# A change to a kernel

A Trainium2 kernel in Tile for eight cores. Each change is traced through the code before it is run; then its result is given, and at the end why.

## The inputs

From the reference program:

~~~python
D_MODEL = 1024
BATCH = 1
SEQ = 128
DEPTH = 2
DEC_BATCH = 1
DEC_SEQ = 512
PAST_LEN = 256
GRID_W = 64
MIX_WIDTH = D_MODEL
ATT_WIDTH = MIX_WIDTH // 2
CONV_WIDTH = MIX_WIDTH - ATT_WIDTH
N_ATT_HEADS = 4
V_HEAD_DIM = ATT_WIDTH // N_ATT_HEADS
QK_HEAD_DIM = V_HEAD_DIM // 2
N_CONV_GROUPS = 8
CONV_K = 3
ROPE_BASE = 10000.0
D_FF = 2816
N_EXPERTS = 8
TOP_K = 2
D_FF_EXPERT = 1408
N_DENSE = (DEPTH + 1) // 2
N_MOE = DEPTH // 2
N_MOD = 6
Q_BLOCK = 128
NORM_EPS = 1e-6
IN_COLS = 3 * ATT_WIDTH + 3 * CONV_WIDTH
kernel_name = 'hybrid_diffattn_shortconv_prefix_dit_step'
_drawn_inputs = setup_float32
def setup_float32(seed: int = 0) -> dict:
    key = jax.random.key(0)
    ks = jax.random.split(key, 21)
    f32 = jnp.float32
    def nrm(k, shape, s):
        return jax.random.normal(k, shape, f32) * s
    return {
        'x_prompt': nrm(ks[0], (BATCH, SEQ, D_MODEL), 1.0),
        'x_sample': nrm(ks[1], (DEC_BATCH, DEC_SEQ, D_MODEL), 1.0),
        'cache_k': nrm(ks[2], (DEC_BATCH, DEPTH, PAST_LEN, N_ATT_HEADS, 2, QK_HEAD_DIM), 1.0),
        'cache_v': nrm(ks[3], (DEC_BATCH, DEPTH, PAST_LEN, N_ATT_HEADS, V_HEAD_DIM), 1.0),
        'c': nrm(ks[4], (DEC_BATCH, D_MODEL), 1.0),
        'c_ctx': nrm(ks[5], (D_MODEL,), 1.0),
        'w_ada': nrm(ks[6], (DEPTH, D_MODEL, N_MOD * D_MODEL), 0.5 * D_MODEL ** -0.5),
        'b_ada': nrm(ks[7], (DEPTH, N_MOD * D_MODEL), 0.01),
        'norm_mix_g': 1.0 + nrm(ks[8], (DEPTH, D_MODEL), 0.02),
        'norm_ffn_g': 1.0 + nrm(ks[9], (DEPTH, D_MODEL), 0.02),
        'w_in': nrm(ks[10], (DEPTH, D_MODEL, IN_COLS), D_MODEL ** -0.5),
        'lambda_qk': nrm(ks[11], (DEPTH, 4, QK_HEAD_DIM), 0.1),
        'subln_g': 1.0 + nrm(ks[12], (DEPTH, V_HEAD_DIM), 0.02),
        'conv_w': nrm(ks[13], (DEPTH, CONV_K, CONV_WIDTH), CONV_K ** -0.5),
        'w_out': nrm(ks[14], (DEPTH, MIX_WIDTH, D_MODEL), MIX_WIDTH ** -0.5),
        'w_gu_dense': nrm(ks[15], (N_DENSE, D_MODEL, 2 * D_FF), D_MODEL ** -0.5),
        'w_down_dense': nrm(ks[16], (N_DENSE, D_FF, D_MODEL), D_FF ** -0.5),
        'w_router': nrm(ks[17], (N_MOE, D_MODEL, N_EXPERTS), D_MODEL ** -0.5),
        'w_gu_moe': nrm(ks[18], (N_MOE, N_EXPERTS, D_MODEL, 2 * D_FF_EXPERT), D_MODEL ** -0.5),
        'w_down_moe': nrm(ks[19], (N_MOE, N_EXPERTS, D_FF_EXPERT, D_MODEL), D_FF_EXPERT ** -0.5),
        'final_g': 1.0 + nrm(ks[20], (D_MODEL,), 0.02),
    }
def setup_float32(seed=0):
    import zlib
    import numpy as np
    out = dict(_drawn_inputs(seed))
    spreads = {}
    factors = {'norm_mix_g': 2.804,
     'norm_ffn_g': 3.576,
     'subln_g': 24.885,
     'final_g': 8.812,
     'cache_k': 8.0,
     'cache_v': 8.0}
    for name, (base, spread) in spreads.items():
        noise = np.random.default_rng([zlib.crc32(name.encode()), seed]).standard_normal(out[name].shape)
        drawn = base * np.exp(spread * noise) if base else spread * noise
        out[name] = __import__('jax').numpy.asarray(drawn.astype(out[name].dtype))
    for name, factor in factors.items():
        out[name] = (out[name] * factor).astype(out[name].dtype)
    return out
def setup_inputs():
    return {k: jnp.asarray(v).astype(jnp.bfloat16) for k, v in setup_float32(0).items()}
~~~

## The kernel

This version passes the check below. Parts that the changes do not touch are left out, as marked.

~~~python
import math
import numpy as np
import concourse.bass as bass
import concourse.tile as tile
from concourse import mybir
from concourse.libnrt import PhysicalAddress
from concourse.replica_groups import get_dma_mask_from_physical, logical_to_physical_core_id
AF = mybir.ActivationFunctionType
ALU = mybir.AluOpType
AX = mybir.AxisListType
BF = mybir.dt.bfloat16
F16 = mybir.dt.float16
F32 = mybir.dt.float32
I32 = mybir.dt.int32
GROUPS = [list(range(8))]
ALL = ("core_a", "core_b", "hbm")
EPS = 1e-6
CAP = 32
REST = 48
def input_shard_spec():
    return {
        "x_prompt": (None, ALL, None),
        "x_sample": (None, ALL, None),
        "c": (None, ALL),
        "c_ctx": (ALL,),
        "w_ada": (None, ALL, None),
        "w_down_dense": (None, ALL, None),
        "w_gu_moe": (None, ALL, None, None),
        "w_down_moe": (None, ALL, None, None),
    }
def _consts():
# ... lines 32 to 43 left out
    c16[:, 384:640] = np.tile(np.arange(1, 33), 8)[None, :]
    c16[:, 640:1024] = np.tile(np.arange(33, 81), 8)[None, :]
# ... lines 46 to 49 left out
    for d in range(64):
        ang[d] = (row if d < 32 else col) * freqs[d % 16]
    cs = np.zeros((128, 1024), np.float32)
    cs[0:64, 0:512] = np.cos(ang) * 0.125
# ... lines 54 to 57 left out
def kernel(tc, ins, outs):
    from contextlib import ExitStack
    es = ExitStack()
    with es:
        es.enter_context(tc.manual_schedule())
        _body(tc, ins, outs, es, ExitStack)
def _body(tc, ins, outs, es, ExitStack):
    nc = tc.nc
    V, S, T = nc.vector, nc.scalar, nc.tensor
    y_p, y_s, new_k, new_v = outs
    c16_np, cs_np = _consts()
    c16_d = nc.inline_tensor(c16_np, name="c16")
    cs_d = nc.inline_tensor(cs_np, name="cs")
    arena = es.enter_context(tc.sbuf_pool(name="arena", bufs=1))
    st = es.enter_context(tc.sbuf_pool(name="st", bufs=1))
    wk = es.enter_context(tc.sbuf_pool(name="wk", bufs=2))
    early = ExitStack()
    wp = early.enter_context(tc.sbuf_pool(name="wp", bufs=1))
    mx = early.enter_context(tc.sbuf_pool(name="mx", bufs=1))
    big = es.enter_context(tc.psum_pool(name="big", bufs=2))
    sml = [es.enter_context(tc.psum_pool(name=f"sml{i}", bufs=1)) for i in range(4)]
    turn = [0]
    def pair(dt=F32, n=1024):
        return big.tile([128, n], dt, name="pair", tag="pair")
    def sbank(dt=F32, n=512, i=None):
        if i is None:
            i = turn[0] % 4
        turn[0] = i + 1
        return sml[i].tile([128, n], dt, name="sbank", tag="sbank")
    dma = nc.sync.dma_start
    SYNC = mybir.DependencyInfo(mybir.DependencyClass.Sync, mybir.DependencyReason.DATA)
    flight = []
    gates = []
    lim = [2.6]
    def load(out, in_, slow=False):
        d = dma(out=out, in_=in_)
        n = 2
        for s in out.shape:
            n *= s
        t = n / (180e3 if slow else 330e3)
        for g in gates:
            tc.add_manual_dep(d.ins, g.ins.name, SYNC, reason="paced load")
        gates.clear()
        acc = t
        for e, et in reversed(flight):
            acc += et
            if acc > lim[0]:
                tc.add_manual_dep(d.ins, e.ins.name, SYNC, reason="paced load")
                break
        flight.append((d, t))
        return d
    c16 = st.tile([128, 1024], F16, name="c16t")
    crow = wp.tile([2, 128], BF, name="crow")
    dma(out=crow[0:1, :], in_=ins["c_ctx"][:].unsqueeze(0))
    dma(out=crow[1:2, :], in_=ins["c"][:, :])
    ada = arena.tile([128, 2, 6144], BF, name="ada", offset=0)
    load(ada[:, 0, 0:2048], ins["w_ada"][0, :, 0:2048])
    dma(out=c16[:, 0:128], in_=c16_d[:, 0:128])
    xr = arena.tile([80, 1024], BF, name="xr", offset=61440)
    vrow = wp.tile([34, 128], BF, name="vrow")
    brow = wp.tile([96, 128], BF, name="brow")
    adma = nc.scalar.dma_start
    S.preload_act_table_set("natural_log_exp_and_others")
    adma(out=xr[16:80, :], in_=ins["x_sample"][0])
    adma(out=xr[0:16, :], in_=ins["x_prompt"][0])
    pid = nc.sync.partition_id()
    hd = nc.sync.snap(pid // 2) if hasattr(nc.sync, "snap") else pid // 2
    win = [arena.tile([128, 8, 512], BF, name="win0", offset=24576), wp.tile([128, 8, 512], BF, name="win1")]
    ck = wp.tile([128, 2, 2, 64], BF, name="ck")
    cv = wp.tile([128, 2, 2, 128], BF, name="cv")
    def win_piece(l, j):
        src = ins["w_in"][l].rearrange("(k p) c -> p k c", p=128)
        if j < 6:
            o = (0, 512, 1024, 2048, 2560, 1536)[j]
            load(win[l][:, :, j * 64:(j + 1) * 64], src[:, :, bass.ds(pid * 64 + o, 64)], True)
        else:
            load(win[l][:, :, 384:512], src[:, :, bass.ds(hd * 128 + 1024, 128)], True)
    def load_ctx(l):
        load(ck[:, l], ins["cache_k"][0, l].rearrange("(t p) h s d -> p t (h s d)", p=128)[:, :, bass.ds(pid * 64, 64)], True)
        load(cv[:, l], ins["cache_v"][0, l].rearrange("(t p) h d -> p t (h d)", p=128)[:, :, bass.ds(hd * 128, 128)], True)
    cw_row = wp.tile([6, 64], BF, name="cw_row")
    dma(out=cw_row[:], in_=ins["conv_w"][:, :, :].rearrange("l j c -> (l j) c")[:, bass.ds(pid * 64, 64)])
    lq = wp.tile([128, 512], BF, name="lq")
    cs = wp.tile([128, 1024], F32, name="cst")
    lim[0] = 100.0
    win_piece(0, 0)
    def loads_first(gate):
        gates.append(gate)
        win_piece(0, 1)
        gates.append(gate)
        load(ck[:, 0], ins["cache_k"][0, 0].rearrange("(t p) h s d -> p t (h s d)", p=128)[:, :, bass.ds(pid * 64, 64)], True)
        for q in range(2):
            gates.append(gate)
            load(cs[:, q * 512:q * 512 + 512], cs_d[:, q * 512:q * 512 + 512])
    wr = st.tile([128, 8, 8], BF, name="wr")
    def loads_start(gate):
        dma(out=c16[:, 128:384], in_=c16_d[:, 128:384])
        lim[0] = 4.8
        gates.append(gate)
        win_piece(0, 3)
        win_piece(0, 4)
        win_piece(0, 6)
        load(cv[:, 0], ins["cache_v"][0, 0].rearrange("(t p) h d -> p t (h d)", p=128)[:, :, bass.ds(hd * 128, 128)], True)
        dma(out=lq[:], in_=ins["lambda_qk"][:, :, :].rearrange("l j d -> (l j d)").unsqueeze(0).to_broadcast([128, 512]))
        win_piece(0, 5)
        dma(out=c16[:, 384:1024], in_=c16_d[:, 384:1024])
        dma(out=wr[:], in_=ins["w_router"][0].rearrange("(k p) e -> p k e", p=128))
    wout = [arena.tile([128, 8, 1024], BF, name="wo0", offset=45056), wp.tile([128, 8, 1024], BF, name="wo1")]
    def load_wout(l):
        src = ins["w_out"][l].rearrange("(k p) c -> p k c", p=128)
        for q in (2, 3, 0, 1):
            load(wout[l][:, q * 2:q * 2 + 2, :], src[:, q * 2:q * 2 + 2, :])
    gu = wp.tile([128, 8, 704], BF, name="gu")
    wd = wp.tile([128, 3, 1024], BF, name="wd")
    def loads_mixer0(gate):
        gates.append(gate)
        for q in range(2):
            load(ada[:, 0, 2048 + q * 2048:4096 + q * 2048], ins["w_ada"][0, :, 2048 + q * 2048:4096 + q * 2048])
        load_wout(0)
        gsrc = ins["w_gu_dense"][0].rearrange("(k p) c -> p k c", p=128)
        load_gu(0, 2)
    def load_gu(q0, q1, gate=None):
        if gate:
            gates.append(gate)
        gsrc = ins["w_gu_dense"][0].rearrange("(k p) c -> p k c", p=128)
        for q in range(q0, q1):
            k = slice(q * 2, q * 2 + 2)
            load(gu[:, k, 0:352], gsrc[:, k, bass.ds(pid * 352, 352)])
            load(gu[:, k, 352:704], gsrc[:, k, bass.ds(pid * 352 + 2816, 352)])
    mg = []
    def loads_dense(gate):
        gates.append(gate)
        load(wd[:, 0:2, :], ins["w_down_dense"][0, 0:256, :].rearrange("(k p) c -> p k c", p=128))
        load(wd[0:96, 2, :], ins["w_down_dense"][0, 256:352, :])
        for q in range(3):
            load(ada[:, 1, q * 2048:2048 + q * 2048], ins["w_ada"][1, :, q * 2048:2048 + q * 2048])
        for j in (0, 1, 6, 3, 4, 5):
            win_piece(1, j)
        load_ctx(1)
        load_wout(1)
    def load_mg(k0, k1, gate):
        gates.append(gate)
        for k in range(k0, k1):
            t_ = arena.tile([128, 2816], BF, name=f"mg{k}", offset=k * 5632)
            load(t_[:, 0:1408], ins["w_gu_moe"][0, 0, k * 128:(k + 1) * 128, 0:1408])
            load(t_[:, 1408:2816], ins["w_gu_moe"][0, 0, k * 128:(k + 1) * 128, 1408:2816])
            mg.append(t_)
    mdh = []
    def load_md(gate):
        gates.append(gate)
        md = arena.tile([128, 11, 1024], BF, name="md", offset=45056)
        mdh.append(md)
        src = ins["w_down_moe"][0, 0].rearrange("(k p) c -> p k c", p=128)
        for a, b in ((0, 2), (2, 4), (4, 6), (6, 8), (8, 10), (10, 11)):
            load(md[:, a:b, :], src[:, a:b, :])
    id16 = c16[:, 0:128]
    perm16 = c16[:, 128:256]
    tri16 = c16[:, 256:384]
    idbf = st.tile([128, 128], BF, name="idbf")
    id2 = st.tile([2, 2], BF, name="id2")
    V.memset(id2[:, 0:1], 0.0)
    V.memset(id2[0:1, 0:1], 1.0)
    V.memset(id2[:, 1:2], 1.0)
    V.memset(id2[0:1, 1:2], 0.0)
    ones_bf = st.tile([128, 128], BF, name="ones_bf")
    V.memset(ones_bf[:], 1.0)
    ones16 = st.tile([128, 128], F16, name="ones16")
    V.memset(ones16[:], 1.0)
    epst = st.tile([128, 1], F32, name="epst")
    V.memset(epst[:], EPS)
    up = wp.tile([64, 2 + 128], F16, name="up")
    us = wp.tile([64, 2 + 512], F16, name="us")
    V.memset(up[:], 0.0)
    V.memset(us[:], 0.0)
    id32 = st.tile([128, 128], F32, name="id32")
    junk = st.tile([128, 512], F16, name="junk")
    V.memset(junk[:], 0.0)
    def warm(n):
        ps = sbank()
        for _ in range(n):
            T.matmul(ps[:], lhsT=junk[:, 0:128], rhs=junk[:], start=True, stop=True)
    ps = sbank(BF, 1024)
    T.transpose(ps[:, 0:2], crow[:], id2[:])
    cT = st.tile([128, 2], F32, name="cT")
    V.tensor_copy(out=cT[:], in_=ps[:, 0:2])
    sgm = st.tile([128, 2], F32, name="sgm")
    S.activation(out=sgm[:], in_=cT[:], func=AF.Exp, scale=-1.0)
    adma(out=brow[:], in_=ins["b_ada"][:, :].rearrange("l (t p) -> (l t) p", p=128))
    adma(out=vrow[0:16, :], in_=ins["norm_mix_g"][:, :].rearrange("l (t p) -> (l t) p", p=128))
    adma(out=vrow[16:32, :], in_=ins["norm_ffn_g"][:, :].rearrange("l (t p) -> (l t) p", p=128))
    adma(out=vrow[32:34, :], in_=ins["subln_g"][:, :])
    V.tensor_scalar(out=sgm[:], in0=sgm[:], scalar1=1.0, scalar2=None, op0=ALU.add)
    V.reciprocal(out=sgm[:], in_=sgm[:])
    sc16 = st.tile([128, 2], F16, name="sc16")
    V.tensor_tensor(out=sc16[:], in0=cT[:], in1=sgm[:], op=ALU.mult)
    V.tensor_copy(out=idbf[:], in_=id16)
    nc.gpsimd.tensor_copy(out=id32[:], in_=id16)
    modp = wp.tile([128, 192], F32, name="modp")
    modg = [arena.tile([128, 8, 32], F32, name="modg0", offset=63488),
            wp.tile([128, 8, 64], F32, name="modg1"), wp.tile([128, 8, 96], F32, name="modg2")]
    mods = st.tile([128, 96, 2], F32, name="mods")
    MR = ((0, 16), (16, 48), (48, 96))
    def exchange(dsts, srcs, patterns, kind="repeat", outs_=None):
        with tc.collective(replica_groups=GROUPS, shared_outs=outs_ or dsts, sems=len(dsts)) as cc:
            incs = [cc.remote_dma_broadcast_einops(d, s, remote_sem=cc.sems[i], **{kind: p})
                    for i, (d, s, p) in enumerate(zip(dsts, srcs, patterns))]
            for i, d in enumerate(dsts):
                cc.wait_inc(cc.sems[i], incs[i], acquire=[d])
    def mod_mms(i):
        t0, t1 = MR[i]
        ps = pair() if i == 1 else sbank()
        for t in range(t0, t1):
            l, tt = t // 48, t % 48
            T.matmul(ps[:, 2 * t:2 * t + 2], lhsT=ada[:, l, tt * 128:(tt + 1) * 128], rhs=sc16[:], start=True, stop=True)
        return ps
    def mod_copy(i, ps):
        t0, t1 = MR[i]
        return V.tensor_copy(out=modp[:, 2 * t0:2 * t1], in_=ps[:, 2 * t0:2 * t1])
    def mod_part(i):
        d = mod_copy(i, mod_mms(i))
        mod_send(i)
        return d
    def mod_send(i, cc=None):
        t0, t1 = MR[i]
        if cc is None:
            exchange([modg[i][:]], [modp[:, 2 * t0:2 * t1]], ["R p f -> S p R f"])
        else:
            inc = cc.remote_dma_broadcast_einops(modg[i][:], modp[:, 2 * t0:2 * t1], remote_sem=cc.sems[2], repeat="R p f -> S p R f")
            cc.wait_inc(cc.sems[2], inc, acquire=[modg[i][:]])
    def mod_fin(i):
        t0, t1 = MR[i]
        n = t1 - t0
        V.tensor_reduce(out=mods[:, t0:t1, :].rearrange("p t c -> p (t c)"),
                        in_=modg[i][:].rearrange("p r f -> p f r"), axis=AX.X, op=ALU.add)
        V.tensor_tensor(out=mods[:, t0:t1, :], in0=mods[:, t0:t1, :],
                        in1=bT[:, t0:t1].unsqueeze(2).to_broadcast([128, n, 2]), op=ALU.add)
    loads_first(mod_part(0))
    xT = st.tile([128, 8, 80], F32, name="xT")
    ps = pair(BF, 2048)
    for k in range(8):
        T.transpose(ps[:, k * 80:(k + 1) * 80], xr[:, k * 128:(k + 1) * 128], idbf[0:80, 0:80])
    T.transpose(ps[:, 1024:1024 + 34], vrow[:], idbf[0:34, 0:34])
    T.transpose(ps[:, 1152:1152 + 96], brow[:], idbf[0:96, 0:96])
    S.activation(out=xT[:].rearrange("p k t -> p (k t)"), in_=ps[:, 0:640], func=AF.Copy)
    vT = st.tile([128, 34], F32, name="vT")
    V.tensor_copy(out=vT[:], in_=ps[:, 1024:1058])
    bT = st.tile([128, 96], F32, name="bT")
    V.tensor_copy(out=bT[:], in_=ps[:, 1152:1248])
    A = st.tile([128, 4, 8, 5], F32, name="A")
    m5 = st.tile([128, 8, 8, 5], F32, name="m5")
    def bc(ap, n):
        sh = list(ap.shape)
        return ap.to_broadcast(sh[:-1] + [n])
    def make_A(i, l, m, goff):
        src = mods[:, l * 48 + m * 8:l * 48 + m * 8 + 8, :]
        gv = vT[:, goff:goff + 8].unsqueeze(2)
        for a_, b_, c_ in ((0, 1, 0), (1, 5, 1)):
            V.scalar_tensor_tensor(out=A[:, i, :, a_:b_], in0=bc(src[:, :, c_:c_ + 1], b_ - a_), scalar=1.0, in1=bc(gv, b_ - a_), op0=ALU.add, op1=ALU.mult)
    def make_m5(i, l, m):
        src = mods[:, l * 48 + m * 8:l * 48 + m * 8 + 8, :]
        for a_, b_, c_ in ((0, 1, 0), (1, 5, 1)):
            V.tensor_copy(out=m5[:, i, :, a_:b_], in_=bc(src[:, :, c_:c_ + 1], b_ - a_))
    def g5(ap):
        return ap.unsqueeze(3).to_broadcast([128, ap.shape[1], 5, 16])
    def t5(ap):
        return ap.rearrange("p k (g t) -> p k g t", g=5)
    def mod(l, m):
        return mods[:, l * 48 + m * 8:l * 48 + m * 8 + 8, :]
    CR = ((0, 16, 0), (16, 80, 1))
    sqt = {}
    def square_half(half):
        ms = slice(half * 4, half * 4 + 4)
        sq = wk.tile([128, 320], BF, name="sq", tag=f"sq{half}")
        S.activation(out=sq[:], in_=xT[:, ms, :].rearrange("p k t -> p (k t)"), func=AF.Square)
        sqt[half] = sq
    def rstd(parts, scale):
        ps = sbank()
        n = parts[0].shape[-1]
        for i, p in enumerate(parts):
            T.matmul(ps[:, 0:n], lhsT=ones_bf[:], rhs=p, start=(i == 0), stop=(i == len(parts) - 1))
        rs = wk.tile([128, 320], F32, name="rs", tag="rs")
        S.activation(out=rs[:, 0:n], in_=ps[:, 0:n], func=AF.Ln, scale=scale, bias=epst[:])
        S.activation(out=rs[:, 0:n], in_=rs[:, 0:n], func=AF.Exp, scale=-0.5)
        return rs
    def stat_parts():
        return [sqt[h][:, k * 80:(k + 1) * 80] for h in range(2) for k in range(4)]
    KP = (slice(0, 2), slice(2, 5), slice(5, 8))
    def norm_mod(i, B, after=None):
        xa = wk.tile([128, 8, 80], F32, name="xa", tag="xa")
        V.tensor_tensor(out=t5(xa[:]), in0=t5(xT[:]), in1=g5(A[:, i]), op=ALU.mult)
        rs = rstd(stat_parts(), 1.0 / 1024)
        h = wk.tile([128, 8, 80], F16, name="h", tag="h")
        last = None
        pieces = [(ms, V) for ms in KP] if i < 3 else [(slice(0, 3), V), (slice(3, 6), V), (slice(6, 8), nc.gpsimd)]
        for ms, E in pieces:
            n = ms.stop - ms.start
# ... lines 354 to 358 left out
    hA = st.tile([128, 5120], F16, name="hA")
    hsA = hA[:, 0:4096].rearrange("p (k f) -> p k f", k=8)
    hpA = hA[:, 4096:5120].rearrange("p (k f) -> p k f", k=8)
    def gather_h(h):
        hsv = hsA.rearrange("p k (r f) -> p k r f", r=8)
        hpv = hpA.rearrange("p k (r f) -> p k r f", r=8)
        pt = "R p k f -> S p k R f"
        exchange([hsv[:, k] for k in KP] + [hpv], [h[:, k, 16:80] for k in KP] + [h[:, :, 0:16]], [pt] * 4)
    def resid(half, mv, g):
        ms = slice(half * 4, half * 4 + 4)
        tm = wk.tile([128, 4, 80], F32, name="tm", tag="tm")
        V.tensor_tensor(out=t5(tm[:]), in0=t5(mv), in1=g5(m5[:, g, ms]), op=ALU.mult)
        eng = V if half else nc.gpsimd
        eng.tensor_tensor(out=xT[:, ms, :], in0=xT[:, ms, :], in1=tm[:], op=ALU.add)
    lam = st.tile([128, 2], F32, name="lam")
    gsub = st.tile([128, 2], F32, name="gsub")
    cwT = wp.tile([64, 6], F32, name="cwT")
    dg = wp.tile([64, 6, 64], F16, name="dg")
    kT = [wp.tile([64, 768], F16, name=f"kT{l}") for l in range(2)]
    LI = [0.8 - 0.6 * math.exp(-0.3 * l) for l in range(2)]
    def small_prep():
        ps = sbank(BF, 1024)
        T.transpose(ps[0:64, 512:518], cw_row[:], idbf[0:6, 0:6])
        for t in range(2):
            T.transpose(ps[0:64, t * 128:(t + 1) * 128], ck[:, 0, t, :], idbf[:])
        V.tensor_copy(out=kT[0][:, 0:256], in_=ps[0:64, 0:256])
        V.tensor_copy(out=cwT[:], in_=ps[0:64, 512:518])
        for j in range(6):
            V.tensor_scalar(out=dg[:, j, :], in0=c16[0:64, 0:64], scalar1=cwT[:, j:j + 1], scalar2=None, op0=ALU.mult)
    def lam_prep():
        P = nc.gpsimd
        lt = wp.tile([128, 4, 64], F32, name="lt")
        lqv = lq[:].rearrange("p (a two d) -> p a two d", two=2, d=64)
        P.tensor_tensor(out=lt[:], in0=lqv[:, :, 0, :], in1=lqv[:, :, 1, :], op=ALU.mult)
        le = st.tile([128, 4], F32, name="le")
# ... lines 394 to 402 left out
    def prep_k1():
        ps = sbank(BF, 1024)
        for t in range(2):
            T.transpose(ps[0:64, t * 128:(t + 1) * 128], ck[:, 1, t, :], idbf[:])
        V.tensor_copy(out=kT[1][:, 0:256], in_=ps[0:64, 0:256])
    kvo = st.tile([128, 2, 192], BF, name="kvo")
    convr = wp.tile([64, 8, 80], F16, name="convr")
    attr = wp.tile([128, 8, 80], F16, name="attr")
    def norm_rows(pe, z, n):
        V.reciprocal(out=z[:], in_=z[:])
        V.tensor_scalar(out=pe[:, 0:n], in0=pe[:, 0:n], scalar1=z[:], scalar2=None, op0=ALU.mult)
    def rows_T(pe, n, i):
        pt = sbank(F16, 1024, i)
        for j in range(n // 128):
            T.transpose(pt[:, j * 128:(j + 1) * 128], pe[:, j * 128:(j + 1) * 128], id16)
        return pt
    def mixer(l, h, hook=None, hook2=None, pre=None, mid=None):
        gather_h(h)
        outs_ = [attr[:], convr[:]] + ([modg[1][:]] if mid else [])
        with tc.collective(replica_groups=GROUPS, shared_outs=outs_, sems=3) as cc:
            mixer_body(l, cc, hook, hook2, pre, mid)
    def mixer_body(l, cc, hook, hook2, pre, mid):
        w = win[l]
        if pre:
            pre()
        warm(8)
        qks = sbank(i=0)
        def proj(dst, c0, n, src, ks=range(8)):
            mms = [T.matmul(dst, lhsT=w[:, k, c0:c0 + n], rhs=src[:, k, :], start=(k == 0), stop=(k == 7)) for k in ks]
            return mms[0]
        gx = sbank(i=1)
        for i, kp_ in enumerate(KP):
            ks = range(kp_.start, kp_.stop)
# ... lines 436 to 440 left out
        u1 = mx.tile([128, 512], F16, name="u1", tag="u1")
        u2 = mx.tile([128, 512], F16, name="u2", tag="u2")
        V.tensor_tensor(out=u1[:], in0=qks[:], in1=cs[:, 0:512], op=ALU.mult)
        V.tensor_tensor(out=u2[:], in0=qks[:], in1=cs[:, 512:1024], op=ALU.mult)
        ro = sbank(i=2)
        T.matmul(ro[:], lhsT=id16, rhs=u1[:], start=True, stop=False)
        T.matmul(ro[:], lhsT=perm16, rhs=u2[:], start=False, stop=True)
        proj(gx[:], 192, 128, hsA, range(3 if l else 0, 8))
        qs = mx.tile([64, 512], F16, name="qs", tag="qs")
        qp = mx.tile([64, 128], F16, name="qp", tag="qp")
        kp = mx.tile([64, 128], F16, name="kp", tag="kp")
        v16 = mx.tile([128, 640], F16, name="v16", tag="v16")
        xs = mx.tile([64, 640], F16, name="xs", tag="xs")
        S.activation(out=qs[:], in_=ro[0:64, :], func=AF.Copy)
        V.tensor_copy(out=kT[l][:, 256:768], in_=ro[64:128, :])
        def score(t):
            s1 = pair()
            T.matmul(s1[:, 0:512], lhsT=qs[:, t * 128:(t + 1) * 128], rhs=kT[l][:, 0:512], start=True, stop=True)
            T.matmul(s1[:, 512:768], lhsT=qs[:, t * 128:(t + 1) * 128], rhs=kT[l][:, 512:768], start=True, stop=True)
            return s1
        PT = mx.tile([128, 6, 512], F16, name="PT", tag="PT")
        PTp = mx.tile([128, 128], F16, name="PTp", tag="PTp")
        def put(eng, pt, t):
            dst, src = PT[:, :, t * 128:(t + 1) * 128], pt[:, 0:768].rearrange("p (j q) -> p j q", q=128)
            if eng is S:
                S.activation(out=dst, in_=src, func=AF.Copy)
            else:
                V.tensor_copy(out=dst, in_=src)
        def row_max(sc, n):
            nm = wk.tile([128, 1], F32, name="nm", tag="nm", bufs=4)
            V.tensor_reduce(out=nm[:], in_=sc, axis=AX.X, op=ALU.max, negate=True)
            return nm
        def row_exp(sc, nm, n):
            pe = mx.tile([128, 768], F16, name="pe", tag="pe", bufs=4)
            z = wk.tile([128, 1], F32, name="z", tag="z", bufs=4)
            S.activation(out=pe[:, 0:n], in_=sc, func=AF.Exp, bias=nm[:], accum_out=z[:])
            return pe, z
        vs_ = sbank(i=3)
        def vals(t):
            for k in range(8):
                T.matmul(vs_[:, t * 128:(t + 1) * 128], lhsT=hsA[:, k, t * 128:(t + 1) * 128], rhs=w[:, k, 384:512], start=(k == 0), stop=(k == 7))
# ... lines 482 to 484 left out
        s0, s1 = score(0), score(1)
        pr = sbank(i=0)
        proj(pr[:, 0:128], 0, 128, hpA)
        nm0 = row_max(s0[:, 0:768], 768)
        p2 = sbank(i=1)
        proj(p2[:, 0:128], 192, 128, hpA)
        proj(p2[0:64, 128:256], 320, 64, hpA)
        gbs = mx.tile([64, 640], F16, name="gbs", tag="gbs")
# ... lines 493 to 502 left out
        vals(1)
        T.matmul(pr[:, 384:512], lhsT=qp[:], rhs=kp[:], start=True, stop=True)
        nmp = row_max(pr[:, 384:512], 128)
        V.tensor_tensor(out=up[:, 1:129], in0=p2[0:64, 0:128], in1=xs[:, 512:640], op=ALU.mult)
# ... lines 507 to 519 left out
        for k in range(8):
            T.matmul(pr[:, 128:256], lhsT=hpA[:, k, :], rhs=w[:, k, 384:512], start=(k == 0), stop=(k == 7))
        T.matmul(pr[:, 256:320], lhsT=kp[:], rhs=c16[0:64, 0:64], start=True, stop=True)
        put(V, pt1, 1)
        S.activation(out=v16[:, 0:512], in_=vs_[:], func=AF.Copy)
# ... lines 525 to 534 left out
        V.tensor_copy(out=kvo[:, l, :], in_=pr[:, 128:320])
        po = [sbank(i=2), sbank(i=1)]
        def pv(t):
            op = po[t // 2][:, (t % 2) * 128:(t % 2) * 128 + 128]
            for j in range(6):
                lhs = cv[:, l, j, :] if j < 2 else v16[:, (j - 2) * 128:(j - 1) * 128]
                T.matmul(op, lhsT=lhs, rhs=PT[:, j, t * 128:(t + 1) * 128], start=(j == 0), stop=(j == 5))
        ato = mx.tile([128, 8, 80], F16, name="ato", tag="ato")
        pv(0)
        pv(1)
        T.matmul(po[0][:, 256:384], lhsT=v16[:, 512:640], rhs=PTp[:], start=True, stop=True)
        S.activation(out=ato[:, 0:4, 16:80], in_=po[0][:, 0:256].rearrange("p (r f) -> p r f", r=4), func=AF.Copy)
        S.activation(out=ato[:, :, 0:16], func=AF.Copy, in_=po[0][:, 256:384].rearrange("p (r f) -> p r f", r=8))
        pv(2)
        pv(3)
        V.tensor_copy(out=ato[:, 4:8, 16:80], in_=po[1][:, 0:256].rearrange("p (r f) -> p r f", r=4))
        gb = sbank(i=3)
        proj(gb[0:64, :], 320, 64, hsA)
        pcv = pair()
        cvo = mx.tile([64, 8, 80], F16, name="cvo", tag="cvo")
        o = mx.tile([128, 320], F32, name="o", tag="o")
        o16 = mx.tile([128, 320], F16, name="o16", tag="o16")
        conv2 = mx.tile([128, 4, 80], F16, name="conv2", tag="conv2")
        if True:
# ... lines 559 to 563 left out
            for q in range(2):
                oq = o[:, q * 160:(q + 1) * 160]
                od = V.scalar_tensor_tensor(out=oq.rearrange("p (h t) -> p h t", h=2), in0=attr[:, 4 * q + 1:4 * q + 4:2, :], scalar=lam[:, l:l + 1], in1=attr[:, 4 * q:4 * q + 3:2, :], op0=ALU.mult, op1=ALU.add)
                sq = wk.tile([128, 320], BF, name="sqo", tag=f"sq{q}")
                S.activation(out=sq[:, 0:160], in_=oq, func=AF.Square)
                sqs.append(sq)
            V.tensor_copy(out=gbs[:, 0:512], in_=gb[0:64, :])
            for j in range(3):
# ... lines 572 to 578 left out
            cc.wait_inc(cc.sems[1], i1, acquire=[convr[:]])
            warm(2)
            for q in range(2):
                V.scalar_tensor_tensor(out=o16[:, q * 160:(q + 1) * 160], in0=o[:, q * 160:(q + 1) * 160], scalar=gsub[:, l:l + 1], in1=r2s[q][:, 0:160], op0=ALU.mult, op1=ALU.mult)
# ... lines 583 to 587 left out
            if mid:
                mid[3]()
        warm(3)
        wo = wout[l]
        pw = [sbank(), sbank()]
        off = lambda m: (m % 4) * 80
        for hp in range(2):
            for m in range(8):
                for hh in (2 * hp, 2 * hp + 1):
                    T.matmul(pw[m // 4][:, off(m):off(m) + 80], lhsT=wo[:, hh, m * 128:(m + 1) * 128], rhs=o16[:, hh * 80:(hh + 1) * 80], start=(hh == 0 and m % 4 == 0), stop=False)
        for m in range(8):
            for r in range(4):
                T.matmul(pw[m // 4][:, off(m):off(m) + 80], lhsT=wo[:, 4 + r, m * 128:(m + 1) * 128], rhs=conv2[:, r, :], start=False, stop=(r == 3 and m % 4 == 3))
            if m % 4 == 3:
                half = m // 4
                resid(half, pw[half][:, 0:320].rearrange("p (m t) -> p m t", m=4), 2 + 4 * l)
                square_half(half)
    send = st.tile([128, 8, 8, 80], F16, name="send")
    recv = hA[:].rearrange("p (r m f) -> p r m f", r=8, m=8)
    def reduce_x():
        qs_ = [slice(0, 3), slice(3, 6), slice(6, 7), slice(7, 8)]
        exchange([recv[:, :, q, :] for q in qs_], [send[:, :, q, :] for q in qs_], ["R p S m f -> S p R m f"] * 4, kind="rearrange", outs_=[hA[:]])
        for i, q in enumerate(qs_):
            n = (q.stop - q.start) * 80
            ps = sbank()
            for r in range(8):
                T.matmul(ps[:, 0:n], lhsT=id16, rhs=recv[:, r, q, :].rearrange("p m f -> p (m f)"), start=(r == 0), stop=(r == 7))
# ... lines 615 to 619 left out
    def dense(h, hook, hooks2):
        gather_h(h)
        warm(8)
        S.preload_act_table_set("silu_and_others")
        act = wp.tile([128, 3, 640], F16, name="act")
        for j in range(3):
            n = 128 if j < 2 else 96
            gp, pp = pair(), sbank()
            order = [(q, c0, k) for p_ in KP for q, c0 in ((0, 0), (1, 352)) for k in range(p_.start, p_.stop)]
            if j:
                order.sort()
            for q, c0, k in order:
                if True:
                    mm_ = T.matmul(gp[0:n, q * 512:(q + 1) * 512], lhsT=gu[:, k, c0 + j * 128:c0 + j * 128 + n], rhs=hsA[:, k, :], start=(k == 0), stop=(k == 7))
                    mm = mm_ if q == 0 and k == 0 else mm
            for q, c0 in ((0, 0), (1, 352)):
                for k in range(8):
# ... lines 637 to 639 left out
            if j == 1:
                hooks2[0]()
            sg = wk.tile([128, 640], F16, name="sg", tag="sg")
            S.activation(out=sg[0:n, 0:512], in_=gp[0:n, 0:512], func=AF.Silu)
            S.activation(out=sg[0:n, 512:640], in_=pp[0:n, 0:128], func=AF.Silu)
            V.tensor_tensor(out=act[0:n, j, 0:512], in0=gp[0:n, 512:1024], in1=sg[0:n, 0:512], op=ALU.mult)
            V.tensor_tensor(out=act[0:n, j, 512:640], in0=pp[0:n, 128:256], in1=sg[0:n, 512:640], op=ALU.mult)
        S.preload_act_table_set("natural_log_exp_and_others")
        g = mod(0, 5)
        for m in range(8):
            sp = pair()
            for a, b in ((0, 512), (512, 640)):
                for j in range(3):
                    n = 128 if j < 2 else 96
                    T.matmul(sp[:, a:b], lhsT=wd[0:n, j, m * 128:(m + 1) * 128], rhs=act[0:n, j, a:b], start=(j == 0), stop=(j == 2))
            sv, pv_ = (x.rearrange("p (r f) -> p r f", r=8) for x in (sp[:, 0:512], sp[:, 512:640]))
            if m % 2 == 1:
                S.activation(out=send[:, :, m, 16:80], in_=sv, func=AF.Identity, scale=g[:, m, 1:2])
                S.activation(out=send[:, :, m, 0:16], in_=pv_, func=AF.Identity, scale=g[:, m, 0:1])
            else:
                V.tensor_scalar(out=send[:, :, m, 16:80], in0=sv, scalar1=g[:, m, 1:2], scalar2=None, op0=ALU.mult)
                V.tensor_scalar(out=send[:, :, m, 0:16], in0=pv_, scalar1=g[:, m, 0:1], scalar2=None, op0=ALU.mult)
                if m in (0, 2, 4):
                    hooks2[1 + m // 2]()
        reduce_x()
    def moe(h):
        early.close()
        late = es.enter_context(tc.sbuf_pool(name="late", bufs=1, reuse_waits="tile"))
        cnts = []
        kvall = late.tile([128, 8, 384], BF, name="kvall")
        def tail_io(mm):
            exchange([kvall[:]], [kvo[:].rearrange("p l f -> p (l f)")], ["R p f -> S p R f"])
            for l in range(2):
                dma(out=new_k[0, l].rearrange("t h s d -> t (h s) d"), in_=kvall[:, :, l * 192 + 128:l * 192 + 192])
                dma(out=new_v[0, l], in_=kvall[:, 0::2, l * 192:l * 192 + 128])
        warm(8)
        xrow = late.tile([80, 1024], F32, name="xrow")
        grow = late.tile([80, 1024], F16, name="grow")
        yr = late.tile([80, 1024], BF, name="yr")
        yA = late.tile([80, 8, 1024], BF, name="yA")
        rsA = late.tile([80, 8], F32, name="rsA")
        fgr = late.tile([80, 1024], BF, name="fgr")
        gT = late.tile([128, 8, 80], F16, name="gT")
        def to_rows(dst, src, dt, idn):
            ps = pair(dt, 1024 if dt is F32 else 2048)
            for k in range(8):
                T.transpose(ps[0:80, k * 128:(k + 1) * 128], src[:, k, :], idn)
            for q in range(2):
                S.activation(out=dst[:, q * 512:q * 512 + 512], in_=ps[0:80, q * 512:q * 512 + 512], func=AF.Copy)
        lp = sbank()
        rows = late.tile([80, 1024], F16, name="rows")
        for k in range(8):
            if k % 4 == 0:
                rp = sbank(F16, 1024)
            T.matmul(lp[0:80, 0:8], lhsT=h[:, k, :], rhs=wr[:, k, :], start=(k == 0), stop=(k == 7))
            T.transpose(rp[0:80, (k % 4) * 128:(k % 4) * 128 + 128], h[:, k, :], id16)
            if k % 4 == 3:
                S.activation(out=rows[:, k // 4 * 512:k // 4 * 512 + 512], in_=rp[0:80, 0:512], func=AF.Copy)
        lg = late.tile([80, 8], F32, name="lg")
        m8 = late.tile([80, 8], F32, name="m8")
        V.max(out=m8[:], in_=lp[0:80, 0:8])
        rt = late.tile([80, 8], F16, name="rt")
        V.tensor_scalar(out=rt[:], in0=lp[0:80, 0:8], scalar1=m8[:, 1:2], scalar2=None, op0=ALU.is_ge)
        pp = sbank()
        T.matmul(pp[0:80, 0:8], lhsT=tri16[0:80, 0:80], rhs=rt[:], start=True, stop=True)
        T.matmul(pp[:, 16:24], lhsT=ones16[0:80, :], rhs=rt[:], start=True, stop=True)
        warm(3)
        pos = late.tile([80, 8], F32, name="pos")
        V.scalar_tensor_tensor(out=pos[:], in0=pp[0:80, 0:8], scalar=1.0, in1=rt[:], op0=ALU.add, op1=ALU.mult)
        gates_ = late.tile([80, 8], F32, name="gates")
        cntm = late.tile([128, 8], F32, name="cntm")
        cnta = late.tile([128, 8, 8], F32, name="cnta")
        def gate_values():
            nm = late.tile([80, 1], F32, name="nm1")
            V.tensor_scalar(out=nm[:], in0=m8[:, 0:1], scalar1=-1.0, scalar2=None, op0=ALU.mult)
            ge = late.tile([80, 8], F32, name="ge")
            S.activation(out=ge[:], in_=lg[:], func=AF.Exp, bias=nm[:])
            V.tensor_tensor(out=ge[:], in0=ge[:], in1=rt[:], op=ALU.mult)
            gz = late.tile([80, 1], F32, name="gz")
            V.tensor_reduce(out=gz[:], in_=ge[:], axis=AX.X, op=ALU.add)
            V.reciprocal(out=gz[:], in_=gz[:])
            V.tensor_scalar(out=gates_[:], in0=ge[:], scalar1=gz[:], scalar2=None, op0=ALU.mult)
        def moe_pass(pool, base, cap, iota, first):
            n = cap * 8
            nt = n // 128
            per = 512 // n
            pos_ = pos
            sel = pool.tile([80, 8, cap], F16, name=f"sel{base}")
            V.tensor_tensor(out=sel[:], in0=iota.rearrange("p (e s) -> p e s", e=8), in1=pos_[:].unsqueeze(2).to_broadcast([80, 8, cap]), op=ALU.is_equal)
            if first:
                V.tensor_copy(out=cntm[:], in_=pp[:, 16:24])
                V.tensor_copy(out=lg[:], in_=lp[0:80, 0:8])
                for a_, b_, c_ in CR:
                    V.tensor_copy(out=gT[:, :, a_:b_], in_=bc(mod(1, 5)[:, :, c_:c_ + 1], b_ - a_))
                XS = pool.tile([128, 8, 8, cap], F16, name="XS")
                XR = pool.tile([128, 8, 8, cap], F16, name="XR")
            else:
                XS = send[:].rearrange("p a b c -> p (a b c)")[:, 0:64 * cap].rearrange("p (k e s) -> p k e s", k=8, e=8)
                XR = hA[:, 0:64 * cap].rearrange("p (k e s) -> p k e s", k=8, e=8)
            for q in range(4):
                for i in range(2):
                    k = q * 2 + i
                    if per == 1 or i == 0:
                        xp = sbank()
                    o = 0 if per == 1 else i * n
                    mm = T.matmul(xp[:, o:o + n], lhsT=rows[:, k * 128:(k + 1) * 128], rhs=sel[:].rearrange("p e s -> p (e s)"), start=True, stop=True)
                    if per == 1:
                        V.tensor_copy(out=XS[:, k].rearrange("p e s -> p (e s)"), in_=xp[:, o:o + n])
                if per > 1:
                    dst = XS[:, q * 2:q * 2 + 2].rearrange("p k e s -> p (k e s)")
                    if q % 2:
                        S.activation(out=dst, in_=xp[:, 0:512], func=AF.Copy)
                    else:
                        V.tensor_copy(out=dst, in_=xp[:, 0:512])
            if first:
                with tc.collective(replica_groups=GROUPS, shared_outs=[XR[:], cnta[:]], sems=5) as cc:
                    inc = [cc.remote_dma_broadcast_einops(XR[:, 2 * q:2 * q + 2], XS[:, 2 * q:2 * q + 2], remote_sem=cc.sems[q], rearrange="R p k S f -> S p k R f") for q in range(4)]
                    ic = cc.remote_dma_broadcast_einops(cnta[:], cntm[:], remote_sem=cc.sems[4], repeat="R p f -> S p R f")
                    for q in range(4):
                        cc.wait_inc(cc.sems[q], inc[q], acquire=[XR[:, 2 * q:2 * q + 2]])
                    cc.wait_inc(cc.sems[4], ic, acquire=[cnta[:]])
                gate_values()
                cmx = late.tile([1, 1], F32, name="cmx")
                V.tensor_reduce(out=cmx[:], in_=cnta[0:1].rearrange("p r e -> p (r e)"), axis=AX.X, op=ALU.max)
                cnt = late.tile([1, 1], I32, name="cnt")
# ... lines 765 to 768 left out
                pb = late.tile([128, 1], F16, name="probe")
                dma(out=fgr[:], in_=ins["final_g"][:].unsqueeze(0).to_broadcast([80, 1024]))
                load_md(V.tensor_copy(out=pb[:], in_=XR[:, 7, 7, cap - 1:cap]))
                cnts.append(cnt)
            else:
                exchange([XR], [XS], ["R p k S f -> S p k R f"], kind="rearrange")
            selg = pool.tile([80, nt, 8, 16], F16, name=f"selg{base}")
            for i in range(nt):
                V.tensor_tensor(out=selg[:, i], in0=sel[:, :, i * 16:(i + 1) * 16], in1=gates_[:].unsqueeze(2).to_broadcast([80, 8, 16]), op=ALU.mult)
            ac = pool.tile([128, 11, n], F16, name=f"ac{base}")
            for j0 in range(0, 11, per):
                js = range(j0, min(j0 + per, 11))
                gp = [sbank(), sbank()]
                for hb, c0 in ((0, 0), (1, 1408)):
                    for j in js:
# ... lines 784 to 786 left out
                if j0 == 0:
                    tp = sbank(F16, 1024)
                    for i in range(nt):
                        T.transpose(tp[:, i * 80:(i + 1) * 80], selg[:, i].rearrange("p e s -> p (e s)"), c16[0:80, 0:80])
                    G = pool.tile([128, nt, 80], F16, name=f"G{base}")
# ... lines 792 to 795 left out
                sg = wk.tile([128, 640], F16, name="sg", tag="sg")
# ... lines 797 to 799 left out
            YS = pool.tile([128, nt, 1024], F16, name=f"YS{base}")
            YR = pool.tile([128, nt, 1024], F16, name=f"YR{base}")
            cols = (slice(0, 256), slice(256, 544), slice(544, 832), slice(832, 1024))
            ssq = pool.tile([80, 4], F32, name=f"ssq{base}")
            def down(q):
                c = cols[q]
                w_ = c.stop - c.start
                for i in range(nt):
                    yp = sbank()
                    o = 0
                    for j in range(11):
                        T.matmul(yp[:, o:o + w_], lhsT=ac[:, j, i * 128:(i + 1) * 128], rhs=mdh[0][:, j, c], start=(j == 0), stop=(j == 10))
                    if i % 2 == 0:
                        V.tensor_copy(out=YS[:, i, c], in_=yp[:, o:o + w_])
                    else:
                        S.activation(out=YS[:, i, c], in_=yp[:, o:o + w_], func=AF.Copy)
            def scatter(q):
                c = cols[q]
                w_ = c.stop - c.start
                po = sbank()
                for i in range(nt):
                    T.matmul(po[0:80, 0:w_], lhsT=G[:, i, :], rhs=YR[:, i, c], start=(i == 0), stop=(i == nt - 1))
                tm = late.tile([80, 288], F32, name="tmr", tag="tmr", bufs=2)
                V.tensor_tensor(out=tm[:, 0:w_], in0=po[0:80, 0:w_], in1=grow[:, c], op=ALU.mult)
                V.tensor_tensor(out=xrow[:, c], in0=xrow[:, c], in1=tm[:, 0:w_], op=ALU.add)
                S.activation(out=tm[:, 0:w_], in_=xrow[:, c], func=AF.Square, accum_out=ssq[:, q:q + 1])
                V.tensor_tensor(out=yr[:, c], in0=xrow[:, c], in1=fgr[:, c], op=ALU.mult)
            sm = pool.tile([80, 2], F32, name=f"sm{base}")
            rsv = sm[:, 1:2]
            with tc.collective(replica_groups=GROUPS, shared_outs=[YR[:], yA[:], rsA[:]], sems=9) as cc:
                def ysend(q):
                    c = cols[q]
                    inc = cc.remote_dma_broadcast_einops(YR[:, :, c], YS[:, :, c], remote_sem=cc.sems[q], rearrange="R (S p) i f -> S (R p) i f")
                    cc.wait_inc(cc.sems[q], inc, acquire=[YR[:, :, c]])
                def xsend(q):
                    c = cols[q]
                    inc = cc.remote_dma_broadcast_einops(yA[:, :, c], yr[:, c], remote_sem=cc.sems[4 + q], repeat="R p f -> S p R f")
                    cc.wait_inc(cc.sems[4 + q], inc, acquire=[yA[:, :, c]])
# ... lines 838 to 858 left out
            for r in range(8):
                if r in (3, 6):
                    S.activation(out=yA[:, r], in_=yA[:, r], func=AF.Copy, scale=rsA[:, r:r + 1])
                else:
                    V.tensor_scalar(out=yA[:, r], in0=yA[:, r], scalar1=rsA[:, r:r + 1], scalar2=None, op0=ALU.mult)
            for r in (slice(0, 1), slice(1, 3), slice(3, 5), slice(5, 7), slice(7, 8)):
                dma(out=y_s[0].rearrange("(r p) d -> p r d", p=64)[:, r], in_=yA[16:80, r])
                dma(out=y_p[0].rearrange("(r p) d -> p r d", p=16)[:, r], in_=yA[0:16, r])
        moe_pass(late, 0, CAP, c16[0:80, 384:640], True)
        def rest():
            with tc.sbuf_pool(name="mc2", bufs=1) as mc2:
                S.preload_act_table_set("silu_and_others")
                moe_pass(mc2, CAP, REST, c16[0:80, 640:1024], False)
        return cnts[0], rest
    square_half(0)
# ... lines 874 to 879 left out
    def mod_mm():
        mps.append(mod_mms(1))
        lam_prep()
    def mod_cp(cc):
        S.activation(out=modp[:, 2 * MR[1][0]:2 * MR[1][1]], in_=mps[0][:, 2 * MR[1][0]:2 * MR[1][1]], func=AF.Copy)
        mod_send(1, cc)
    def mod_mid2():
        mod_fin(1)
    def mod_mid3():
        make_m5(2, 0, 2)
        make_A(1, 0, 4, 16)
        make_m5(1, 0, 3)
    mixer(0, h, loads_mixer0, lambda d: load_gu(2, 4, d), small_prep, (mod_mm, mod_cp, mod_mid2, mod_mid3))
    h = norm_mod(1, 1)
    def after_gu():
        mod_part(2)
    def after_down0():
        mod_fin(2)
    def after_down1():
        make_A(2, 1, 1, 8)
        make_m5(4, 1, 0)
        make_m5(5, 1, 3)
        make_m5(6, 1, 2)
        make_A(3, 1, 4, 24)
    dense(h, loads_dense, (after_gu, after_down0, after_down1, prep_k1))
    h = norm_mod(2, 4)
    def mixer1_loads(mm):
        load_mg(0, 6, mm)
# ... lines 908 to 914 left out
~~~

## The check

Each version is built for the chip and then run in the instruction-level simulator with its race detector on. The run must end, and the outputs must be finite and agree with the reference within bounds. A version can fail by a data race, a semaphore race, a deadlock, NaN or inf, wrong values, a read of memory that it has not written, or a refusal by the build. The simulator fills memory that was never written with NaN and refuses most reads of bytes that still belong to an earlier tile. Tile gives a tile its slot at its first write; tiles of one tag take their slots in the order in which the code first writes them, while other ready work may be reordered; a deadlock over slots is found when the kernel is built. The race detector takes semaphore waits and drains, with what follows from them, as order. Queue order serves between TensorE's matmuls and transposes, except in the row-tile case below; on another engine it does not order a compute instruction's write after an earlier compute instruction's read, whatever the distance. It also counts as data races, when nothing orders them, two engines on one PSUM bank and 32-partition quadrant, reads included; two matmuls from different row tiles of one tiling mode into one bank and quadrant; and two Pool instructions in which different Q7 cores both read or both write the same 16 partitions, the cores being counted from each operand's start partition. A wait on an engine's compute instruction covers its earlier compute instructions. Most reads of SBUF or PSUM bytes last written under another tensor's name are refused, padding included.

## Change 1, to the kernel above

~~~diff
--- before.py
+++ after.py
@@ -116,10 +116,13 @@
     xr = arena.tile([80, 1024], BF, name="xr", offset=61440)
     vrow = wp.tile([34, 128], BF, name="vrow")
     brow = wp.tile([96, 128], BF, name="brow")
-    adma = nc.scalar.dma_start
     S.preload_act_table_set("natural_log_exp_and_others")
-    adma(out=xr[16:80, :], in_=ins["x_sample"][0])
-    adma(out=xr[0:16, :], in_=ins["x_prompt"][0])
+    dma(out=xr[16:80, :], in_=ins["x_sample"][0])
+    dma(out=xr[0:16, :], in_=ins["x_prompt"][0])
+    dma(out=brow[:], in_=ins["b_ada"][:, :].rearrange("l (t p) -> (l t) p", p=128))
+    dma(out=vrow[0:16, :], in_=ins["norm_mix_g"][:, :].rearrange("l (t p) -> (l t) p", p=128))
+    dma(out=vrow[16:32, :], in_=ins["norm_ffn_g"][:, :].rearrange("l (t p) -> (l t) p", p=128))
+    dma(out=vrow[32:34, :], in_=ins["subln_g"][:, :])
     pid = nc.sync.partition_id()
     hd = nc.sync.snap(pid // 2) if hasattr(nc.sync, "snap") else pid // 2
     win = [arena.tile([128, 8, 512], BF, name="win0", offset=24576), wp.tile([128, 8, 512], BF, name="win1")]
@@ -139,9 +142,10 @@
     dma(out=cw_row[:], in_=ins["conv_w"][:, :, :].rearrange("l j c -> (l j) c")[:, bass.ds(pid * 64, 64)])
     lq = wp.tile([128, 512], BF, name="lq")
     cs = wp.tile([128, 1024], F32, name="cst")
-    lim[0] = 100.0
-    win_piece(0, 0)
     def loads_first(gate):
+        lim[0] = 100.0
+        gates.append(gate)
+        win_piece(0, 0)
         gates.append(gate)
         win_piece(0, 1)
         gates.append(gate)
@@ -242,10 +246,6 @@
     V.tensor_copy(out=cT[:], in_=ps[:, 0:2])
     sgm = st.tile([128, 2], F32, name="sgm")
     S.activation(out=sgm[:], in_=cT[:], func=AF.Exp, scale=-1.0)
-    adma(out=brow[:], in_=ins["b_ada"][:, :].rearrange("l (t p) -> (l t) p", p=128))
-    adma(out=vrow[0:16, :], in_=ins["norm_mix_g"][:, :].rearrange("l (t p) -> (l t) p", p=128))
-    adma(out=vrow[16:32, :], in_=ins["norm_ffn_g"][:, :].rearrange("l (t p) -> (l t) p", p=128))
-    adma(out=vrow[32:34, :], in_=ins["subln_g"][:, :])
     V.tensor_scalar(out=sgm[:], in0=sgm[:], scalar1=1.0, scalar2=None, op0=ALU.add)
     V.reciprocal(out=sgm[:], in_=sgm[:])
     sc16 = st.tile([128, 2], F16, name="sc16")
@@ -693,6 +693,8 @@
                 rp = sbank(F16, 1024)
             T.matmul(lp[0:80, 0:8], lhsT=h[:, k, :], rhs=wr[:, k, :], start=(k == 0), stop=(k == 7))
             T.transpose(rp[0:80, (k % 4) * 128:(k % 4) * 128 + 128], h[:, k, :], id16)
+            if k in (2, 5):
+                warm(1)
             if k % 4 == 3:
                 S.activation(out=rows[:, k // 4 * 512:k // 4 * 512 + 512], in_=rp[0:80, 0:512], func=AF.Copy)
         lg = late.tile([80, 8], F32, name="lg")
~~~

### Trace

1. The diff, hunk by hunk.
 - Hunk 1: `adma` goes. The loads of `xr`, `brow` and `vrow` move to `dma`, which is the SP queue, ahead of `partition_id`.
 - Hunk 2: `lim[0] = 100.0` and `win_piece(0, 0)` move into `loads_first`, behind a gate. This touches `win[0][:, :, 0:64]`, `gates` and `flight`.
 - Hunk 3: the old `adma` loads of `brow` and `vrow` are removed from after the `Exp` on `sgm`.
 - Hunk 4: in `moe`, `warm(1)` is added at k = 2 and k = 5 of the router loop. It touches `turn`, the pools `sml[0..3]` with tag `sbank`, and `junk`.

2. Hunks 1 and 3: are the moved loads complete, under the same names, before their readers?
 - `xr` rows 16:80 and 0:16 together cover all 80 partitions. `brow` is 96 rows. `vrow` gets 0:16, 16:32 and 32:34, so 34 rows.
 - The readers are `T.transpose(ps[:, k * 80:(k + 1) * 80], xr[...], ...)`, `T.transpose(ps[:, 1024:1024 + 34], vrow[:], ...)` and the `brow` one. Each is traced after the loads, so Tile records read-after-write dependencies on the DMA semaphores.
 - The tiles `vrow` and `brow` are made before the new loads.
 - The Trainium skill's DMA page says completion is not FIFO per issuing engine, so queue position is not what orders this; the waits on the tiles are.
 - Every use of `adma` printed is in a removed line. The hidden lines cannot be checked for another use.
 - This closes.

3. Hunk 1, space: `xr` occupies arena bytes 61440 to 63488 per partition (1024 × 2 = 2048). `modg0` starts at 63488. `ada` ends at 2 × 6144 × 2 = 24576. `win0` takes 24576 to 32768. No tile or offset changed, so nothing new overlaps. `wo0` runs from 45056 to 61440, and its end meets the start of `xr`.

4. Hunk 2: can the new gate form a cycle with `win_piece(0, 0)`?
 - The gate is the result of `mod_part(0)`, the `V.tensor_copy` into `modp`. It needs the matmuls on `ada[:, 0, 0:2048]` and `sc16`.
 - Those need the loads of `ada`, `crow` and `c16[:, 0:128]`. The last feeds `idbf`, which the copy does not need. All are issued on SP before `loads_first`.
 - So the SP queue waits on a Vector instruction whose inputs are already issued ahead of it. `xr`, `vrow` and `brow` are also ahead.
 - `add_manual_dep` gives a Sync edge, and `gates.clear()` empties the list after one load. The next `gates.append(gate)` refills it for `win_piece(0, 1)`.
 - No cycle appears.

5. Hunk 2: does the pacing or the data change?
 - With `lim[0]` at 2.6 only the first `ada` load runs, with `flight` empty, as before. `lim[0]` is 100 before `win_piece(0, 0)` and returns to 4.8 in `loads_start`.
 - `win[0]` columns 0:64 are still written once, from `bass.ds(pid * 64 + 0, 64)`. `pid` is defined before `win_piece` runs.
 - The projection that reads `w` comes in `mixer`, traced after this.
 - This closes.

6. Hunk 4, operands: `warm(1)` makes one tile by `ps = sbank()` and does one 128 × 512 matmul from `junk`, which was set by `V.memset(junk[:], 0.0)`. The output is 512 F32, which is 2 KiB, one bank. It is F16 into F32 PSUM, so it is legal. Its `start=True` clears bits only in its own bank and quadrants, so `lp`'s open sum would be harmed only if the bank were the same one. Which bank does it get?

7. The rotation by hand. `sbank()` takes `turn[0] % 4` and sets `turn[0] = i + 1`. Let `lp = sbank()` get pool a. All following indices are mod 4.
 - k = 0: `rp` gets a+1. Matmul into `lp` with start, transpose into `rp`. k = 1: the same tiles.
 - k = 2: `warm(1)` gets a+2. Its earlier tenant belongs to work before the loop (the `warm(8)` ahead of `lp` has a−1, and a+2 is older or equal), so this wait ends.
 - k = 3: `rows` columns 0:512 are copied out of `rp`.
 - k = 4: `rp` gets a+3, which is the tile of that `warm(8)`. Its matmuls are earlier on TensorE, so it is free.
 - k = 5: matmul into `lp`, transpose into `rp`, then `warm(1)` gets a+4 = a. That is `lp`'s pool, with `bufs=1` and the one tag `sbank`.

8. Is `lp` released by then?
 - Its accessors still to come are the matmuls of k = 6 and k = 7 (`start=(k == 0), stop=(k == 7)`), `V.max(out=m8[:], in_=lp[0:80, 0:8])`, the `is_ge` into `rt`, and in `moe_pass` `V.tensor_copy(out=lg[:], in_=lp[0:80, 0:8])`.
 - The release follows all of them. So the warm matmul waits for `lg`'s copy, which waits for the k = 7 matmul.
 - The k = 6 and k = 7 matmuls stand behind that warm matmul on TensorE, which takes matmuls in program order. The chain is: warm at k = 5, then the release of `lp`, then the k = 7 matmul, then the warm again. That is a cycle.

9. Can the scheduler step round it?
 - Moving the k = 6 and k = 7 matmuls, `V.max`, `pp`'s matmuls (pool a+1) and the `lg` copy ahead of the warm matmul would break the cycle. Those are tiles of other pools or an existing tile, so the slot order alone does not forbid it.
 - But `kernel` enters `tc.manual_schedule()`, which points to the order of the code being kept per engine.

10. Does the old code hold the same reuse harmlessly? It had `lp` a, `rp` a+1, `rp` a+2, `pp` a+3, then `warm(3)` at a. That `warm(3)` also waits for the `lg` copy, but every matmul that the copy needs (k = 7, `pp`) stands before it on TensorE. So no cycle arose there. The two new calls move the wrap from after the loop into it.

11. Weighing. The DMA moves close. The deciding place is the second `warm(1)`, at k = 5, which asks for the single slot of `lp` while `lp`'s accumulation is unfinished. The forecast is a slot deadlock found at the build. The remaining doubt is whether the scheduler may lift the later `lp` matmuls over the blocked one.

Verdict before the run: it deadlocks (chance of passing: 14 in 100).

### Result

The version deadlocked.

~~~text
concourse.bass_interp.DeadlockException: Deadlock detected!
Tile sbank_1614 (needed by I-1615, InstMatmult from kernel.py::242) is waiting for a slot of tag 'sbank' (without tag= or offset=, a tile's tag is its name) of pool 'sml0' (bufs=1); all of that tag's slots are held by sbank_1595.
If the tiles on a line above must be live at the same time, raise bufs= for their tag or give some of them another tag.
Core 0, ins I-1616, InstMatmult from kernel.py::694 deadlocked waiting for instruction I-1615, InstMatmult from kernel.py::242 to start in instruction I-1616
Core 0, ins I-1617, InstMatmult from kernel.py::695 deadlocked waiting for instruction I-1616, InstMatmult from kernel.py::694 to start in instruction I-1617
Core 0, ins I-1618, InstMatmult from kernel.py::694 deadlocked waiting for instruction I-1617, InstMatmult from kernel.py::695 to start in instruction I-1618
Core 0, ins I-1618, InstMatmult from kernel.py::694 deadlocked waiting for instruction I-1616, InstMatmult from kernel.py::694 to start in instruction I-1618
Core 0, ins I-1619, InstMatmult from kernel.py::695 deadlocked waiting for instruction I-1618, InstMatmult from kernel.py::694 to start in instruction I-1619
Core 0, ins I-1619, InstMatmult from kernel.py::695 deadlocked waiting for instruction I-1617, InstMatmult from kernel.py::695 to start in instruction I-1619
Core 0, ins I-1620, InstActivation from kernel.py::699 deadlocked waiting for instruction I-1617, InstMatmult from kernel.py::695 to complete in instruction I-1620
Core 0, ins I-1620, InstActivation from kernel.py::699 deadlocked waiting for instruction I-1619, InstMatmult from kernel.py::695 to complete in instruction I-1620
Core 0, ins I-1623, InstMax from kernel.py::702 deadlocked waiting for instruction I-1618, InstMatmult from kernel.py::694 to complete in instruction I-1623
Core 0, ins I-1625, InstTensorScalarPtr from kernel.py::704 deadlocked waiting for instruction I-1623, InstMax from /
~~~

## Trying a fix

Steps 7 and 8 found it. I-1615, line 242, is the k = 5 warm matmul; sbank_1595 in sml0 is `lp`; I-1616 and I-1618, line 694, are its matmuls at k = 6 and 7. Both warm calls need a bank other than those of `lp` and `rp`.

~~~diff
--- before.py
+++ after.py
@@ -237,6 +237,6 @@
     junk = st.tile([128, 512], F16, name="junk")
     V.memset(junk[:], 0.0)
-    def warm(n):
-        ps = sbank()
+    def warm(n, i=None):
+        ps = sbank(i=i)
         for _ in range(n):
             T.matmul(ps[:], lhsT=junk[:, 0:128], rhs=junk[:], start=True, stop=True)
@@ -688,4 +688,5 @@
                 S.activation(out=dst[:, q * 512:q * 512 + 512], in_=ps[0:80, q * 512:q * 512 + 512], func=AF.Copy)
         lp = sbank()
+        wb = (turn[0] + 1) % 4
         rows = late.tile([80, 1024], F16, name="rows")
         for k in range(8):
@@ -695,5 +696,5 @@
             T.transpose(rp[0:80, (k % 4) * 128:(k % 4) * 128 + 128], h[:, k, :], id16)
             if k in (2, 5):
-                warm(1)
+                warm(1, wb)
             if k % 4 == 3:
                 S.activation(out=rows[:, k // 4 * 512:k // 4 * 512 + 512], in_=rp[0:80, 0:512], func=AF.Copy)
~~~

With `lp` in pool a, both warm tiles take a+2, and the second follows only the first on TensorE. The `rp` tiles take a+1 and a+3. `pp` then reuses a+3 after the second `rp` is copied, whose transposes precede it. `warm(3)` is at a, as in the passing kernel, and later turns match it. The remaining risk is a fault of the moved loads that this deadlock hid; their dependencies appear complete. Chance of passing: 90 in 100.

The patched version passed the check.

The pass bears out that the request at k = 5 for the slot of `lp` was the fault, and that the moved loads hide no second fault for the check; it was not run on a chip. The patch cures the fault and keeps both warm calls. The k = 2 call keeps its pool a+2, and only the k = 5 call moves. Given up: `pp` now waits for the copy of the second `rp`.

## Why change 1 failed

A one-slot pool gives its slot to a new tile only after the last use of the old one. For `lp` that use is the copy into `lg`, as the code shows, and it needs matmuls that stand behind the new request on TensorE. Before the change the first request to wrap to this pool was `warm(3)`, and every `lp` matmul stood before it.

On a chip. The build stops while the instructions are being ordered, so no program exists and nothing reaches a chip.

The trace in hindsight. The forecast was right. Steps 7 and 8 decided it, and their count of the pools holds. Step 4 lists `c16[:, 0:128]` among the inputs and takes it back in its next sentence. Step 9 guessed from `tc.manual_schedule()` that later matmuls would not pass the blocked one; the message settles it, since the k = 6 matmul waits for the warm matmul to start. In step 7 the earlier tenant of the k = 2 pool lies partly in left-out lines; the request at k = 2 did not block, and the patched version, which keeps it in that pool, passed.

To carry over. When a call that takes a tile from a rotating set of one-slot pools is added while an earlier tile is still in use, count the requests from that tile's own to its last use. If the count wraps while anything that the last use needs stands behind the new tile's first write on an engine that keeps its order, as the later matmuls into `lp` do here, the slot wait is a cycle.
